# Even mixer: stick-breaking heads reworked into head pairs with late and first bank phases, with a new pacing scheme for the top-k and modulation side work

A Trainium2 kernel in Tile, reviewed for correctness before it was run.

## The reference

~~~python
import math
import jax
import jax.numpy as jnp
from jax import lax
import numpy as np
D_MODEL = 1024
BATCH = 1
SEQ = 512
DEPTH = 2
HEAD_DIM = 64
BLOCK_Q = 128
ROPE_THETA = 10000.0
LN_EPS = 1e-5
N_SB_HEADS = D_MODEL // (2 * HEAD_DIM)
N_DSA_HEADS = D_MODEL // (2 * HEAD_DIM)
N_IDX_HEADS = 4
IDX_DIM = 64
DSA_TOPK_MAX = 256
N_DIFF_HEADS = D_MODEL // (2 * HEAD_DIM)
DIFF_DIM = HEAD_DIM
D_FF = ((-(-8 * D_MODEL // 3)) + 255) // 256 * 256
SB_W = N_SB_HEADS * HEAD_DIM
DSA_W = N_DSA_HEADS * HEAD_DIM
EVEN_SPLITS = (SB_W, SB_W, SB_W, DSA_W, HEAD_DIM, HEAD_DIM, N_IDX_HEADS * IDX_DIM, IDX_DIM, N_IDX_HEADS)
EVEN_IN = sum(EVEN_SPLITS)
EVEN_OUT = SB_W + DSA_W
DIFF_W = N_DIFF_HEADS * 2 * DIFF_DIM
N_EVEN = (DEPTH + 1) // 2
N_ODD = DEPTH // 2
ALPHA = (2 * DEPTH) ** 0.25
BETA = (8 * DEPTH) ** -0.25
kernel_name = 'hybrid_sb_dsa_diff_block'
F32 = jnp.float32
def layer_norm(x, g, b):
    x32 = x.astype(F32)
    mu = jnp.mean(x32, axis=-1, keepdims=True)
    var = jnp.mean(jnp.square(x32 - mu), axis=-1, keepdims=True)
    return ((x32 - mu) * lax.rsqrt(var + LN_EPS) * g.astype(F32) + b.astype(F32)).astype(x.dtype)
def rms_norm(x, g):
    x32 = x.astype(F32)
    ms = jnp.mean(jnp.square(x32), axis=-1, keepdims=True)
    return (x32 * lax.rsqrt(ms + LN_EPS) * g.astype(F32)).astype(x.dtype)
def rope_tables(positions, dim):
    inv = ROPE_THETA ** (-jnp.arange(0, dim, 2, dtype=F32) / dim)
    ang = positions.astype(F32)[..., None] * inv
    return jnp.cos(ang)[:, :, None, :], jnp.sin(ang)[:, :, None, :]
def apply_rope(t, cos, sin):
    t32 = t.astype(F32)
    half = t.shape[-1] // 2
    t1, t2 = t32[..., :half], t32[..., half:]
    return jnp.concatenate([t1 * cos - t2 * sin, t2 * cos + t1 * sin], axis=-1).astype(t.dtype)
def to_blocks(t):
    b, s = t.shape[:2]
    return t.reshape((b, s // BLOCK_Q, BLOCK_Q) + t.shape[2:]).swapaxes(0, 1)
def from_blocks(o):
    nb, b, bq = o.shape[:3]
    return o.swapaxes(0, 1).reshape((b, nb * bq) + o.shape[3:])
def stick_breaking_attention(q, k, v):
    s_len, d = q.shape[1], q.shape[-1]
    scale = d ** -0.5
    key_pos = jnp.arange(s_len)
    def block(args):
        qb, start = args
        z = jnp.einsum('bqhd,bshd->bhqs', qb, k, preferred_element_type=F32) * scale
        qpos = start + jnp.arange(BLOCK_Q)
        past = key_pos[None, :] < qpos[:, None]
        log_keep = jnp.where(past, jax.nn.log_sigmoid(-z), 0.0)
        suffix = lax.cumsum(log_keep, axis=3, reverse=True) - log_keep
        w = jnp.where(past, jnp.exp(jax.nn.log_sigmoid(z) + suffix), 0.0)
        return jnp.einsum('bhqs,bshd->bqhd', w.astype(v.dtype), v)
    starts = jnp.arange(s_len // BLOCK_Q) * BLOCK_Q
    return from_blocks(lax.map(block, (to_blocks(q), starts)))
def dsa_attention(q, k, v, q_idx, k_idx, w_idx):
    s_len, d = q.shape[1], q.shape[-1]
    topk = min(DSA_TOPK_MAX, s_len // 4)
    key_pos = jnp.arange(s_len)
    gather = jax.vmap(lambda t, i: t[i])
    def block(args):
        qb, qib, wb, start = args
        qpos = start + jnp.arange(BLOCK_Q)
        causal = key_pos[None, :] <= qpos[:, None]
        logits = jnp.einsum('bqhe,bse->bhqs', qib, k_idx, preferred_element_type=F32) * IDX_DIM ** -0.5
        score = jnp.einsum('bhqs,bqh->bqs', jax.nn.relu(logits), wb.astype(F32))
        score = jnp.where(causal[None], score, -jnp.inf)
        _, sel = lax.top_k(score, topk)
        valid = sel <= qpos[None, :, None]
        kg = gather(k, sel)
        vg = gather(v, sel)
        s = jnp.einsum('bqhd,bqkd->bhqk', qb, kg, preferred_element_type=F32) * d ** -0.5
        s = jnp.where(valid[:, None], s, -jnp.inf)
        p = jax.nn.softmax(s, axis=-1)
        return jnp.einsum('bhqk,bqkd->bqhd', p.astype(vg.dtype), vg)
    starts = jnp.arange(s_len // BLOCK_Q) * BLOCK_Q
    return from_blocks(lax.map(block, (to_blocks(q), to_blocks(q_idx), to_blocks(w_idx), starts)))
def diff_attention(q, k, v, lam):
    s_len, d = q.shape[1], q.shape[-1]
    key_pos = jnp.arange(s_len)
    def block(args):
        qb, start = args
        qpos = start + jnp.arange(BLOCK_Q)
        causal = key_pos[None, :] <= qpos[:, None]
        s = jnp.einsum('bqhcd,bshcd->bhcqs', qb, k, preferred_element_type=F32) * d ** -0.5
        p = jax.nn.softmax(jnp.where(causal, s, -jnp.inf), axis=-1)
        a = p[:, :, 0] - lam * p[:, :, 1]
        return jnp.einsum('bhqs,bshe->bqhe', a.astype(v.dtype), v)
    starts = jnp.arange(s_len // BLOCK_Q) * BLOCK_Q
    return from_blocks(lax.map(block, (to_blocks(q), starts)))
def even_mixer(h, cos, sin, w_in, w_out):
    b, s, _ = h.shape
    idx, acc = [], 0
    for width in EVEN_SPLITS[:-1]:
        acc += width
        idx.append(acc)
    q_sb, k_sb, v_sb, q_dsa, k_dsa, v_dsa, q_ix, k_ix, w_ix = jnp.split(h @ w_in, idx, axis=-1)
    o_sb = stick_breaking_attention(q_sb.reshape(b, s, N_SB_HEADS, HEAD_DIM),
                                    k_sb.reshape(b, s, N_SB_HEADS, HEAD_DIM),
                                    v_sb.reshape(b, s, N_SB_HEADS, HEAD_DIM))
    o_dsa = dsa_attention(apply_rope(q_dsa.reshape(b, s, N_DSA_HEADS, HEAD_DIM), cos, sin),
                          apply_rope(k_dsa[:, :, None], cos, sin)[:, :, 0],
                          v_dsa,
                          apply_rope(q_ix.reshape(b, s, N_IDX_HEADS, IDX_DIM), cos, sin),
                          apply_rope(k_ix[:, :, None], cos, sin)[:, :, 0],
                          w_ix * N_IDX_HEADS ** -0.5)
    o = jnp.concatenate([o_sb.reshape(b, s, SB_W), o_dsa.reshape(b, s, DSA_W)], axis=-1)
    return o @ w_out
def odd_mixer(h, cos, sin, w_in, lam_q1, lam_k1, lam_q2, lam_k2, subln_g, w_out, lambda_init):
    b, s, _ = h.shape
    q, k, v = jnp.split(h @ w_in, 3, axis=-1)
    q = apply_rope(q.reshape(b, s, 2 * N_DIFF_HEADS, DIFF_DIM), cos, sin).reshape(b, s, N_DIFF_HEADS, 2, DIFF_DIM)
    k = apply_rope(k.reshape(b, s, 2 * N_DIFF_HEADS, DIFF_DIM), cos, sin).reshape(b, s, N_DIFF_HEADS, 2, DIFF_DIM)
    v = v.reshape(b, s, N_DIFF_HEADS, 2 * DIFF_DIM)
    lam = (jnp.exp(jnp.sum(lam_q1.astype(F32) * lam_k1.astype(F32)))
           - jnp.exp(jnp.sum(lam_q2.astype(F32) * lam_k2.astype(F32))) + lambda_init)
    o = diff_attention(q, k, v, lam)
    o = rms_norm(o, subln_g) * (1.0 - lambda_init)
    return o.reshape(b, s, DIFF_W) @ w_out
def swiglu(h, w_gate, w_up, w_down):
    return (jax.nn.silu(h @ w_gate) * (h @ w_up)) @ w_down
def setup_inputs(seed: int = 0) -> dict:
    key = jax.random.key(seed)
    ks = jax.random.split(key, 24)
    def nrm(i, shape, scale):
        return jax.random.normal(ks[i], shape, F32) * scale
    return {
        'x': nrm(0, (BATCH, SEQ, D_MODEL), 1.0),
        'c': nrm(1, (BATCH, D_MODEL), 1.0),
        'positions': jnp.broadcast_to(jnp.arange(SEQ, dtype=jnp.int32), (BATCH, SEQ)),
        'w_mod': nrm(2, (DEPTH, D_MODEL, 6 * D_MODEL), 0.1 * D_MODEL ** -0.5),
        'b_mod': nrm(3, (DEPTH, 6 * D_MODEL), 0.01),
        'w_in_even': nrm(4, (N_EVEN, D_MODEL, EVEN_IN), D_MODEL ** -0.5),
        'w_out_even': nrm(5, (N_EVEN, EVEN_OUT, D_MODEL), BETA * EVEN_OUT ** -0.5),
        'w_in_odd': nrm(6, (N_ODD, D_MODEL, 3 * DIFF_W), D_MODEL ** -0.5),
        'lam_q1': nrm(7, (N_ODD, DIFF_DIM), 0.1),
        'lam_k1': nrm(8, (N_ODD, DIFF_DIM), 0.1),
        'lam_q2': nrm(9, (N_ODD, DIFF_DIM), 0.1),
        'lam_k2': nrm(10, (N_ODD, DIFF_DIM), 0.1),
        'subln_g': 1.0 + nrm(11, (N_ODD, 2 * DIFF_DIM), 0.02),
        'w_out_odd': nrm(12, (N_ODD, DIFF_W, D_MODEL), BETA * DIFF_W ** -0.5),
        'ln_mix_g': 1.0 + nrm(13, (DEPTH, D_MODEL), 0.02),
        'ln_mix_b': nrm(14, (DEPTH, D_MODEL), 0.02),
        'w_gate': nrm(15, (DEPTH, D_MODEL, D_FF), D_MODEL ** -0.5),
        'w_up': nrm(16, (DEPTH, D_MODEL, D_FF), D_MODEL ** -0.5),
        'w_down': nrm(17, (DEPTH, D_FF, D_MODEL), BETA * D_FF ** -0.5),
        'ln_ffn_g': 1.0 + nrm(18, (DEPTH, D_MODEL), 0.02),
        'ln_ffn_b': nrm(19, (DEPTH, D_MODEL), 0.02),
    }
def reference(x, c, positions, w_mod, b_mod, w_in_even, w_out_even, w_in_odd, lam_q1, lam_k1,
              lam_q2, lam_k2, subln_g, w_out_odd, ln_mix_g, ln_mix_b, w_gate, w_up, w_down,
              ln_ffn_g, ln_ffn_b):
    cos, sin = rope_tables(positions, HEAD_DIM)
    mod = jnp.einsum('bd,ldm->lbm', jax.nn.silu(c), w_mod) + b_mod[:, None, :]
    for i in range(DEPTH):
        sh_m, sc_m, g_m, sh_f, sc_f, g_f = [t[:, None, :] for t in jnp.split(mod[i], 6, axis=-1)]
        h = x * (1.0 + sc_m) + sh_m
        if i % 2 == 0:
            y = even_mixer(h, cos, sin, w_in_even[i // 2], w_out_even[i // 2])
        else:
            j = i // 2
            lambda_init = 0.8 - 0.6 * math.exp(-0.3 * i)
            y = odd_mixer(h, cos, sin, w_in_odd[j], lam_q1[j], lam_k1[j], lam_q2[j], lam_k2[j],
                          subln_g[j], w_out_odd[j], lambda_init)
        x = layer_norm(ALPHA * x + (1.0 + g_m) * y, ln_mix_g[i], ln_mix_b[i])
        h = x * (1.0 + sc_f) + sh_f
        y = swiglu(h, w_gate[i], w_up[i], w_down[i])
        x = layer_norm(ALPHA * x + (1.0 + g_f) * y, ln_ffn_g[i], ln_ffn_b[i])
    return x
_drawn_inputs = setup_inputs
def setup_inputs(seed=0):
    import zlib
    import numpy as np
    out = dict(_drawn_inputs(seed))
    spreads = {}
    factors = {'b_mod': 3.051,
     'lam_q1': 33.536,
     'lam_k1': 52.408,
     'lam_q2': 26.441,
     'lam_k2': 41.327,
     'subln_g': 23.43}
    for name, (base, spread) in spreads.items():
        noise = np.random.default_rng([zlib.crc32(name.encode()), seed]).standard_normal(out[name].shape)
        drawn = base * np.exp(spread * noise) if base else spread * noise
        out[name] = jnp.asarray(drawn.astype(out[name].dtype))
    for name, factor in factors.items():
        out[name] = (out[name] * factor).astype(out[name].dtype)
    return out
~~~

## The kernel before

This version passed the check below.

Parts that the change does not touch are left out, as marked.

~~~python
import math
from contextlib import ExitStack, nullcontext
import concourse.bass as bass
import concourse.tile as tile
from concourse import mybir
from concourse._compat import with_exitstack
F32 = mybir.dt.float32
F32R = mybir.dt.float32r
I32 = mybir.dt.int32
AF = mybir.ActivationFunctionType
OP = mybir.AluOpType
AX = mybir.AxisListType
PSUM = bass.MemoryType.PSUM
P = 128
S = 512
D = 1024
KT = D // P
EPS = 1e-5
ALPHA = 4.0 ** 0.25
NEG = -1e30
TAKEN = -3e38
LAMBDA_INIT = 0.8 - 0.6 * math.exp(-0.3)
TURN_AT = 6
SB_FILL = 1.0
DSA_FILL = 0.65
DIFF_FILL = 1.3
L1 = 2
TAIL1 = 1
TAIL2 = 1
LEAD1 = 2
LEAD2 = 3
ODD0 = 3
L2 = 3
SEGS = [(0, 6), (6, 6), (12, 6), (18, 4)]
HALF = [slice(0, S), slice(S, 2 * S)]
HALVES = [(0, 256), (256, 256)]
TWO_PI_A = 6.28125
TWO_PI_B = 0.0019350051879882812
TWO_PI_C = 3.019916050561733e-07
ROUND = 12582912.0
@with_exitstack
def hybrid_kernel(ctx, tc, x, c, positions, w_mod, b_mod, w_in_even, w_out_even, w_in_odd,
                  lam_q1, lam_k1, lam_q2, lam_k2, subln_g, w_out_odd, ln_mix_g, ln_mix_b,
                  w_gate, w_up, w_down, ln_ffn_g, ln_ffn_b, cst, out):
    nc = tc.nc
    pe, act, dve, pool, sp = nc.tensor, nc.scalar, nc.vector, nc.gpsimd, nc.sync
    cp = ctx.enter_context(tc.tile_pool(name="cp", bufs=1))
    sb = ctx.enter_context(tc.tile_pool(name="sb", bufs=1))
    ps = ctx.enter_context(tc.tile_pool(name="ps", bufs=1, space=PSUM))
    def T(tag, shape, dt, bufs, name=None):
        return sb.tile(shape, dt, tag=tag, name=name or tag, bufs=bufs)
    def acc(name="pp"):
        return ps.tile([P, S], F32, tag="pp", name=name, bufs=2)
    def bank(name="z"):
        return ps.tile([P, S], F32, tag="z", name=name, bufs=6)
    def wd(name, dt=F32):
        return T("wd", [P, S], dt, 5, name)
    def ab(name, dt=F32, n=1280):
        return T("ab", [P, 1280], dt, 5, name)[:, :n]
    def r1(name, dt=F32):
        return T("r1", [P, S], dt, 24, name)
    def raw(name="raw"):
        return T("raw", [P, 2048], F32, 2, name)
    ct = cp.tile([P, P + 2], F32, name="ct")
    crow = cp.tile([KT, P], F32, name="crow")
# ... lines 66 to 68 left out
    inv_col, sign_col = ct[:, P:P + 1], ct[:, P + 1:P + 2]
    pos_i = wd("pos_i", I32)
    sp.dma_start(pos_i, bass.AP(tensor=positions.tensor, offset=positions.offset, ap=[[0, P], [1, S]]))
    vr1 = wd("vr1")
    sp.dma_start(vr1[:96, :P], b_mod.rearrange("l (k p) -> (l k) p", p=P))
    xa = [cp.tile([P, D], F32, name=f"xa{b}") for b in range(4)]
    vr2 = T("wm", [P, S], F32, 3, "vr2")
    for i, v in enumerate((ln_mix_g, ln_mix_b, ln_ffn_g, ln_ffn_b)):
        pool.dma_start(vr2[16 * i:16 * i + 16, :P], v.rearrange("l (k p) -> (l k) p", p=P))
    pool.dma_start(vr2[64:65, :P], subln_g)
    ct2 = T("wm", [P, S], F32, 3, "ct2")
    cst_r = cp.tile([P, 4, P], F32R, name="cst_r")
    ident_r, negtri_r, negones_r, bias_sb_r = (cst_r[:, i, :] for i in range(4))
    bias_c = cp.tile([P, S], F32, name="bias_c")
    ones_m = cp.tile([P, 32], F32, name="ones_m")
    dve.memset(ones_m, 1.0)
    mhalf = cp.tile([P, 32], F32, name="mhalf")
    dve.memset(mhalf, -0.5)
    cols1 = cp.tile([P, 96], F32, name="cols1")
    cols2 = cp.tile([P, 65], F32, name="cols2")
    sc_bc = cp.tile([P, KT, 32], F32, name="sc_bc")
    silu_c = cp.tile([P, KT], F32, name="silu_c")
    pv = bank("pv")
    pe.transpose(pv[:, :KT], crow, ident[:KT, :KT])
    act.activation(silu_c, pv[:, :KT], AF.Silu)
    dve.tensor_copy(sc_bc, silu_c.unsqueeze(2).to_broadcast([P, KT, 32]))
    pv = bank("pv")
    pe.transpose(pv[:, :96], vr1[:96, :P], ident[:96, :96])
    dve.tensor_copy(cols1, pv[:, :96])
    def late_consts():
        pv = bank("pv")
        pe.transpose(pv[:, :65], vr2[:65, :P], ident[:65, :65])
        dve.tensor_copy(cols2, pv[:, :65])
        dve.tensor_copy(ident_r, ident)
        dve.tensor_copy(cst_r[:, 1:4, :].rearrange("p a b -> p (a b)"), ct2[:, :3 * P])
        dve.memset(bias_c[:, :3 * P], 0.0)
        dve.tensor_copy(bias_c[:, 3 * P:], ct2[:, 3 * P:4 * P])
    modc = cp.tile([P, 2, 48], F32, name="modc")
    def mod_cols(pm, n, dst, bias):
        s = wd("mods")[:, :n]
        dve.transpose(s, pm)
        dve.tensor_add(dst, s.rearrange("p (m e) -> p m e", e=32)[:, :, 0], bias)
    def quads(t):
        return t.rearrange("k (m q p) -> k q m p", q=4, p=32)
    der = cp.tile([P, 18, KT], F32, name="der")
    def mod_load(m):
        w = w_mod[0].rearrange("(k p) (j c) -> p k j c", p=P, j=6)
        ts = []
        for k0 in (0, 4):
            t = ab("wm", n=D).rearrange("p (j k c) -> p j k c", j=2, k=4)
            ts.append(t)
            for j in range(2):
                sp.dma_start(t[:, j], w[:, k0:k0 + 4, j, P * m:P * m + P])
        return ts
    def mod_start(m, ts):
        pm = bank("pm")[:, :64]
        for k in range(KT):
            v = ts[k // 4][:, :, k % 4, :]
            for q in range(4):
                pe.matmul(pm[32 * q:32 * q + 32, :].rearrange("a (j p) -> a j p", j=2), lhsT=sc_bc[:, k, :],
                          rhs=v[:, :, 32 * q:32 * q + 32], start=(k == 0), stop=(k == KT - 1), skip_group_check=True)
        s = wd("mods")[:, :64]
        dve.transpose(s, pm)
        pair = lambda t: t.rearrange("p (j m) -> p j m", j=2)[:, :, m]
        dve.tensor_add(pair(modc[:, 0, 0:16]), s.rearrange("p (j e) -> p j e", j=2)[:, :, 0], pair(cols1[:, 0:16]))
        norm_done["mod"] = dve.tensor_scalar(der[:, 12, m:m + 1], modc[:, 0, 8 + m:9 + m], 1.0, None, op0=OP.add).ins
    def h_turn(m):
        px = bank("px")
        for b in range(4):
            pe.transpose(px[:, P * b:P * b + P], xa[b][:, P * m:P * m + P], ident)
        return px
    def h_start(m, px):
        t = r1("xt")
        s1, s2 = der[:, 12, m:m + 1], modc[:, 0, m:m + 1]
        act.activation(hh[m], px, AF.Identity, scale=s1, bias=s2)
        dve.tensor_scalar(t, px, s1, s2, op0=OP.mult, op1=OP.add)
        norm_done["h"] = dve.tensor_tensor(hl[m], t, hh[m], op=OP.subtract).ins
    def row_of(v, name, t=None):
        if t is None:
            t = T("row", [P, D], F32, 2, name)
        sp.dma_start(t, bass.AP(tensor=v.tensor, offset=v.offset, ap=[[0, P], [1, D]]))
        return t
    rows = {}
    def mod_side(l, i, wide=False):
        if i in (2, 5):
            rows[l, i] = row_of(b_mod[l, D * i:D * i + D], "grow")
        def load(h, k0, n):
            t = (ab("wm", n=D) if wide else T("wm", [P, S], F32, 3, "wm")).rearrange("p (k c) -> p k c", c=S)
            c0 = D * i + S * h
            sp.dma_start(t, w_mod[l, P * k0:P * k0 + P * n, c0:c0 + S].rearrange("(k p) c -> p k c", p=P))
            return t
        n = 2 if wide else 1
        todo = [(h, k0) for h in range(2) for k0 in range(0, KT, n)]
        ahead = []
        for h in range(2):
            a = T("wm", [P, S], F32, 3, "macc")
            for k0 in range(0, KT, n):
                while todo and len(ahead) < (2 if wide else 1):
                    ahead.append(load(*todo.pop(0), n))
                t = ahead.pop(0)
                for k in range(n):
                    with after_norm("use" if "use" in norm_done else "dve"):
                        if k0 + k == 0:
                            dve.tensor_scalar(a, t[:, k, :], silu_c[:, 0:1], None, op0=OP.mult)
                        else:
                            dve.scalar_tensor_tensor(a, t[:, k, :], silu_c[:, k0 + k:k0 + k + 1], a, op0=OP.mult, op1=OP.add)
                    yield
            if wide:
                yield
            pm = (bank if wide else acc)("pm")
            if i in (2, 5):
                r = rows[l, i][:, S * h:S * h + S]
                ah, al = (T("wm", [P, S], F32R, 3, n) if wide else wd(n, F32R) for n in ("mh", "ml"))
                act.activation(ah, a, AF.Copy)
                dve.tensor_tensor(al, a, ah, op=OP.subtract)
                pe.matmul(pm, lhsT=negones_r, rhs=ah, start=True, stop=False)
                pe.matmul(pm, lhsT=negones_r, rhs=al, start=False, stop=True)
                if not wide:
                    t = wd("pmc")
                    act.activation(t, pm, AF.Copy)
                    pm = t
                dve.scalar_tensor_tensor(r, r, 1.0, pm, op0=OP.add, op1=OP.subtract)
            else:
                for q in range(4):
                    pe.matmul(pm[32 * q:32 * q + 32, :P].rearrange("a (m p) -> a m p", p=32), lhsT=ones_m, rhs=quads(a)[:, q],
                              start=True, stop=True, skip_group_check=True)
                j = 8 * i + 4 * h
                if not wide:
                    t = wd("pmc")
                    act.activation(t[:, :P], pm[:, :P], AF.Copy)
                    pm = t
                mod_cols(pm[:, :P], P, modc[:, l, j:j + 4], cols1[:, 48 * l + j:48 * l + j + 4])
    def mcol(l, i):
        return modc[:, l, 8 * i:8 * i + 8]
    def drain(*gens):
        for g in gens:
            for _ in g:
                pass
    made, filling = set(), [None]
    def need(*tiles):
        while not all(id(t) in made for t in tiles):
            next(filling[0])
    def weave(main, fill, ratio):
        owed = 0.0
        filling[0] = fill
        for cost in main:
            owed += cost * ratio
            while owed > 0:
                got = next(fill, None)
                if got is None:
                    break
                owed -= got
    def chain(*gens):
        for g in gens:
            yield from g
    def beside(main, side, every):
        for i, cost in enumerate(main):
            if i % every == every - 1:
                next(side, None)
            yield cost
    norm_done = {}
    def after_norm(e):
        return tc.issue_after(norm_done[e]) if e in norm_done else nullcontext()
    low = [dve]
    def low_on(*engines):
        low[:] = engines
    def split_w(src):
        n = src.shape[1] * src.shape[2]
        oh, ol = (T(t, [P, 1024], F32R, 4)[:, :n].rearrange("p (k m) -> p k m", m=src.shape[2]) for t in ("wh", "wl"))
        act.activation(oh, src, AF.Copy)
        e = low.pop(0)
        low.append(e)
        with after_norm("dve"):
            e.tensor_tensor(ol, src, oh, op=OP.subtract)
        return oh, ol
    def split_first(src):
# ... lines 245 to 247 left out
        for k0 in range(0, nk, per):
            wh, wl = (r1(t, F32R).rearrange("p (k m) -> p k m", m=m) for t in ("fh", "fl"))
            act.activation(wh, src[:, k0:k0 + per, :], AF.Copy)
            with after_norm("mix"):
                dve.tensor_tensor(wl, src[:, k0:k0 + per, :], wh, op=OP.subtract)
            out += [(wh[:, j, :], wl[:, j, :]) for j in range(per)]
        return out
# ... lines 255 to 257 left out
    def mm3(o, a, b, start, stop):
        (ah, al), (bh, bl) = a, b
        pe.matmul(o, lhsT=ah, rhs=bh, start=start, stop=False, skip_group_check=True)
        pe.matmul(o, lhsT=ah, rhs=bl, start=False, stop=False, skip_group_check=True)
        pe.matmul(o, lhsT=al, rhs=bh, start=False, stop=stop, skip_group_check=True)
    hh, hl = [None] * KT, [None] * KT
    def new_h():
        for m in range(KT):
            hh[m] = T("hh", [P, S], F32R, KT)
            hl[m] = T("hl", [P, S], F32R, KT)
    def hk(k, cs):
        return hh[k][:, cs], hl[k][:, cs]
    ALL = slice(0, S)
    def load_cols(w, c0, n):
        t = raw()[:, :KT * n].rearrange("p (k m) -> p k m", m=n)
        sp.dma_start(t, w[:, c0:c0 + n].rearrange("(k p) m -> p k m", p=P))
        return t
    def col_tiles(w, c0, uses):
        for i in range(0, len(uses), 2):
            t = load_cols(w, c0 + P * i, 2 * P)
            for j in range(2):
                yield t[:, :, P * j:P * j + P], uses[i + j]
    def dense(tiles, ahead=False):
        later, tiles = None, iter(tiles)
        def fetch():
# ... lines 283 to 306 left out
    def dense_first(tiles, halves, before=None, split=None):
# ... lines 308 to 320 left out
        for _, use, o, n in group:
            later = use(o)
            if later:
                later()
    def proj_tokens(w, c0, evac, parts=((0, 1, 2, 3),), split=None):
        ws = []
        for kk in range(0, KT, 4):
# ... lines 328 to 342 left out
    cos_t = cp.tile([P, S], F32, name="cos_t")
    sin_t = cp.tile([P, S], F32, name="sin_t")
# ... lines 345 to 364 left out
    def rope_sines():
# ... lines 366 to 368 left out
        with tc.issue_after(last.ins):
            act.preload_act_table_set("natural_log_exp_and_others")
    def rope(dst, scale):
        def use(o):
            q = wd("rq")
# ... lines 374 to 381 left out
        return use
    def keep(dst, scale=1.0):
        def use(o):
            act.activation(dst, o, AF.Copy, scale=scale)
            made.add(id(dst))
        return use
    def partial(o, b, cs, grow, first):
        if grow is None:
            dve.tensor_tensor(xa[b][:, cs], xa[b][:, cs], o, op=OP.add)
# ... lines 391 to 397 left out
    def ln_cols(i, g, b, sc, sh):
        G, B = der[:, 2 * i, :], der[:, 2 * i + 1, :]
# ... lines 400 to 416 left out
    def turn(bs, cols, g, bb):
        G, B = cols
# ... lines 419 to 454 left out
    def rows_w(w, k0, nk, h):
        t = raw()[:, :nk * S].rearrange("p (k m) -> p k m", m=S)
        sp.dma_start(t, w[P * k0:P * k0 + P * nk, S * h:S * h + S].rearrange("(k p) m -> p k m", p=P))
        return t
    def down(w, k0, ops, grow, first):
        nk = len(ops)
        for h in range(2):
# ... lines 462 to 472 left out
            for b in range(4):
                partial(os[b], b, HALF[h], grow, first)
    def down_beside(w, k0, ops, grow, first):
        for h in range(2):
            t = rows_w(w, k0, 4, h)
# ... lines 478 to 485 left out
    def down_lead(w, k0, ops, lead=4, gate=None):
# ... lines 487 to 503 left out
        return ws, os
    def down_last(w, k0, ops, grow, after, lead=0, fold=False):
        ws, os = down_lead(w, k0, ops, lead, grow if fold else None)
        for b in range(4):
# ... lines 508 to 552 left out
    W = w_in_even[0]
# ... lines 554 to 556 left out
    vd = cp.tile([P, 4, 64], F32, name="vd")
    wix = cp.tile([P, 4, 4], F32, name="wix")
# ... lines 559 to 576 left out
    def key_and(dst, n, name):
        def use(o):
            a = beside_k[name] = ab(name, n=S)
            act.activation(a[:64 + n, :], o[:64 + n, :], AF.Copy)
            t = wd("rt")
            for p0 in (0, 32):
                sp.dma_start(t[p0:p0 + 32, :], a[p0 ^ 32:(p0 ^ 32) + 32, :])
            dve.tensor_tensor(t[:64, :], t[:64, :], sin_t[:64, :], op=OP.mult)
            q = wd("rq")
            pool.tensor_tensor(q[:64, :], a[:64, :], cos_t[:64, :], op=OP.mult)
            dve.tensor_tensor(dst[:64, :], q[:64, :], t[:64, :], op=OP.add)
            sp.dma_start(dst[64:, :], dst[:64, :])
            made.add(id(dst))
        return use
    def first_products():
        tiles = [(tk, key_and(kd, 64, "kv")), (ti, key_and(kix, 4, "kw")), (tq[:, :, 0:P], rope(qix[0], 0.125)),
                 (tq[:, :, P:256], rope(qix[1], 0.125)), (tqs, keep(qk_sb[0][0], 0.125)), (tks, keep(qk_sb[0][1]))]
        group = []
        for i, (src, use) in enumerate(tiles):
            n = src.shape[-1]
            if i < 4:
                ws = [[T(t, [P, 1024], F32R, 4)[:, :KT * n].rearrange("p (k m) -> p k m", m=n) for t in ("wh", "wl")]]
            else:
                ws = [[r1(t, F32R).rearrange("p (k m) -> p k m", m=n) for t in ("fh", "fl")] for _ in range(2)]
            group.append((src, use, ws, (acc if i < 2 else bank)("pf"), n))
        def split_part(k0, k1):
            for src, _, ws, _, _ in group:
                wh, wl = ws[k0 // 4 if len(ws) > 1 else 0]
                e = slice(k0 % wh.shape[1], k0 % wh.shape[1] + k1 - k0)
                act.activation(wh[:, e, :], src[:, k0:k1, :], AF.Copy)
                dve.tensor_tensor(wl[:, e, :], src[:, k0:k1, :], wh[:, e, :], op=OP.subtract)
        tables = rope_tables()
        mod_start(0, mts[0])
        split_part(0, 2)
        h_start(0, h_turn(0))
        for k in range(KT):
            if k in (1, 3):
                split_part(k + 1, 2 * k + 2)
            if k >= 4:
                with after_norm("h"):
                    for _ in range(4):
                        next(tables, None)
            if k == KT - 1:
                drain(tables)
                rope_sines()
            for i, (src, use, ws, o, n) in enumerate(group):
                if i == 0 and k < KT - 1:
                    mod_start(k + 1, mts[k + 1])
                    h_start(k + 1, h_turn(k + 1))
                wh, wl = ws[k // 4 if len(ws) > 1 else 0]
                kk = k % wh.shape[1]
                mm3(o[:n], (wh[:, kk, :], wl[:, kk, :]), hk(k, ALL), k == 0, k == KT - 1)
# ... lines 629 to 636 left out
    def index_scores():
        pv = bank("pv")
        for b in range(4):
            pe.transpose(pv[:, 64 * b:64 * b + 64], beside_k["kv"][64:, P * b:P * b + P], ident[64:, 64:])
            pe.transpose(pv[:, 256 + 4 * b:260 + 4 * b], beside_k["kw"][64:68, P * b:P * b + P], ident[64:68, 64:68])
        act.activation(vd.rearrange("p b m -> p (b m)"), pv[:, :256], AF.Copy)
        dve.tensor_scalar(wix.rearrange("p b m -> p (b m)"), pv[:, 256:272], 0.5, None, op0=OP.mult)
        yield 0.7
        for i in range(3, 0, -1):
            n = P * (i + 1)
            sc = r1("score")[:, :n]
            scores[i] = sc
            dve.memset(sc[:, :P * i], 0.0)
            dve.tensor_copy(sc[:, P * i:], bias_c[:, 3 * P:])
            for hd in range(4):
                pb = 64 * (hd % 2)
                o = bank("ix")[:, :n]
                pe.matmul(o, lhsT=qix[hd // 2][pb:pb + 64, P * i:P * i + P], rhs=kix[pb:pb + 64, :n], start=True, stop=True)
                t = wd("ixr")[:, :n]
                act.activation(t, o, AF.Relu)
                dve.scalar_tensor_tensor(sc, t, wix[:, i, hd:hd + 1], sc, op0=OP.mult, op1=OP.add)
                if hd % 2:
                    yield
    def top_keys():
        for i in range(3, 0, -1):
            sc = scores[i]
            for r in range(16):
                top = T("top8", [P, 8], F32, 2)
                dve.max(out=top, in_=sc)
                dve.match_replace(out=sc, in_to_replace=top, in_values=sc, imm_value=TAKEN)
                yield
            mb = r1("maskb")[:, :P * (i + 1)]
            dve.tensor_scalar(mb, sc, -2e38, NEG, op0=OP.is_ge, op1=OP.mult)
            maskb[i] = mb
    v_sb = [None] * 4
    def evac_v(b, o):
        v_sb[b] = r1("v_sb")
        act.activation(v_sb[b], o, AF.Copy)
    oT = [None] * 8
    def put_o(hp, o):
        a, b = r1("o_h", F32R), r1("o_l", F32R)
        if hp < 7:
            t = wd("ot")
            act.activation(t, o, AF.Copy)
            act.activation(a, t, AF.Copy)
            pool.tensor_tensor(b, t, a, op=OP.subtract)
        else:
            act.activation(a, o, AF.Copy)
            dve.tensor_tensor(b, o, a, op=OP.subtract)
        oT[hp] = (a, b)
    STRIP = ((0, 0, 0, 512), (1, 0, 512, 384), (2, 0, 1024, 256), (1, 384, 896, 128))
    SPAN = ((0, 0, 512), (1, 512, 1024), (2, 1024, 1280))
    def sb_heads(qk):
        Z, WT = {}, {}
        def scores_of(h):
            q, k = qk[h // 2]
            need(q, k)
            pb = 64 * (h % 2)
            z = Z[h] = [bank("za"), bank("zb"), bank("zc")]
            for s, (i, f, _, n) in enumerate(STRIP):
                pe.matmul(z[i][:, f:f + n], lhsT=k[pb:pb + 64, P * s:P * s + P], rhs=q[pb:pb + 64, P * s:S],
                          start=(f == 0), stop=False, skip_group_check=True)
                pe.matmul(z[i][:, f:f + P], lhsT=ident_r, rhs=bias_sb_r, start=False, stop=True, skip_group_check=True)
            hi, lo = ab("hi", F32R), ab("lo", F32R)
            for i, a, b in SPAN:
                zi, e, l = z[i][:, :b - a], slice(a, b), wd("l")[:, :b - a]
                act.activation(l, zi, AF.Abs)
                act.activation(l, l, AF.Exp, scale=-1.0)
                act.activation(l, l, AF.Ln, bias=1.0)
                dve.scalar_tensor_tensor(l, zi, 0.0, l, op0=OP.max, op1=OP.add)
                dve.tensor_copy(hi[:, e], l)
                pool.tensor_tensor(lo[:, e], l, hi[:, e], op=OP.subtract)
            WT[h] = hi, lo
            return 4.3 if h > 5 else 2.3
        def suffix(h):
            z, (hi, lo) = Z[h], WT[h]
            for s in (0, 1, 3, 2):
                i, f, _, n = STRIP[s]
                for s2 in range(s, 4):
                    _, _, c2, n2 = STRIP[s2]
                    for op in (hi, lo):
                        pe.matmul(z[i][:, f + n - n2:f + n], lhsT=negtri_r if s2 == s else negones_r,
                                  rhs=op[:, c2:c2 + n2], start=False, stop=True, skip_group_check=True)
            w = ab("w")
            for i, a, b in SPAN:
                act.activation(w[:, a:b], z[i][:, :b - a], AF.Exp)
            WT[h] = w
            return 2.1
        def mix(hp):
            o = Z[2 * hp + 1][0]
            for s, (_, _, c0, n) in enumerate(STRIP):
                for j in range(2):
                    h = 2 * hp + j
                    pe.matmul(o[64 * j:64 * j + 64, S - n:S], lhsT=v_sb[s][:, 64 * h:64 * h + 64], rhs=WT[h][:, c0:c0 + n],
                              start=(s == 0), stop=(s == 3), skip_group_check=True)
            put_o(hp, o)
            return 2.1
        yield scores_of(0)
        yield scores_of(1)
        for hp in range(4):
            yield suffix(2 * hp)
            if hp < 3:
                yield scores_of(2 * hp + 2)
            yield suffix(2 * hp + 1)
            yield mix(hp)
            if hp < 3:
                yield scores_of(2 * hp + 3)
    turned = [None]
    def masked(e, nm, z, m):
        dve.tensor_tensor_reduce(out=e, in0=z, in1=m, scale=-1.0, scalar=3e38, op0=OP.add, op1=OP.min, accum_out=nm)
    def both_scores(zs, q, k, cs, n):
        terms = ((0, 0), (0, 1), (1, 0))
        for g, (a, b) in enumerate(terms):
            for j, z in enumerate(zs):
                own = slice(64 * j, 64 * j + 64)
                pe.matmul(z, lhsT=q[a][own, cs], rhs=k[b][own, :n], start=(g == 0), stop=(g == 2), skip_group_check=True)
    def transposed(e, i, eng):
        n = P * (i + 1)
        t = bank("tp")
        for s in range(i + 1):
            turned[0] = pe.transpose(t[:, P * s:P * s + P], e[:, P * s:P * s + P], ident).ins
        a = wd("pt")
        if eng is act:
            act.activation(a[:, :n], t[:, :n], AF.Copy)
        else:
            eng.tensor_copy(a[:, :n], t[:, :n])
        return a
    def pipeline(units, stages, tail):
        st = [{} for _ in units]
        last = max(lag for _, lag in stages)
        for t in range(len(units) + last):
            for f, lag in stages:
                u = t - lag
                if 0 <= u < len(units):
                    yield f(units[u], st[u])
            if t >= len(units) - 1:
                yield tail
    def dsa_heads(qd, kd):
        O, Q, K = {}, {}, []
        def halves_of(hp):
            need(kd, qd[hp])
            if not K:
                K.extend((r1("kd_h", F32R), r1("kd_l", F32R)))
                act.activation(K[0], kd, AF.Copy)
                dve.tensor_tensor(K[1], kd, K[0], op=OP.subtract)
            Q[hp] = r1("qd_h", F32R), r1("qd_l", F32R)
            act.activation(Q[hp][0], qd[hp], AF.Copy)
            dve.tensor_tensor(Q[hp][1], qd[hp], Q[hp][0], op=OP.subtract)
        def one(u, st):
            hp, i = u
            if hp == 0 and i == 0:
                halves_of(0)
            if i == 2 and hp < 3:
                halves_of(hp + 1)
            n = P * (i + 1)
            e = ab("e", n=1024)
            es = st["e"] = [e[:, S * j:S * j + n] for j in range(2)]
            ss, rr = T("ss", [P, 2], F32, 8), T("rr", [P, 2], F32, 8)
            zs = [bank("zq")[:, :n] for _ in range(2)]
            both_scores(zs, Q[hp], K, slice(P * i, P * i + P), n)
            for j, z in enumerate(zs):
                nm = T("nm", [P, 1], F32, 8)
                masked(es[j], nm, z, maskb[i])
                act.activation(es[j], es[j], AF.Exp, scale=-1.0, bias=nm, accum_out=ss[:, j:j + 1])
            dve.reciprocal(rr, ss)
            for j in range(2):
                dve.tensor_scalar(es[j], es[j], rr[:, j:j + 1], None, op0=OP.mult)
            return 0.34 * (i + 1)
        def two(u, st):
            hp, i = u
            st["t"] = [transposed(st["e"][j], i, act if i > 1 else dve) for j in range(2)]
            return 0.22 * (i + 1)
        def three(u, st):
            hp, i = u
            if hp not in O:
                O[hp] = bank("o_dsa")
            o = O[hp]
            for s in range(i + 1):
                for j in range(2):
                    pe.matmul(o[64 * j:64 * j + 64, P * i:P * i + P], lhsT=vd[:, s, :], rhs=st["t"][j][:, P * s:P * s + P],
                              start=(s == 0), stop=(s == i), skip_group_check=True)
            if i == 3:
                put_o(4 + hp, o)
            return 0.3 * (i + 1)
        yield from pipeline([(hp, i) for hp in range(4) for i in range(4)], ((one, 0), (two, L1), (three, L1 + 1)), TAIL1)
    qk_sb += [(r1("q_sb"), r1("k_sb")) for _ in range(3)]
    def even_rest():
        def qk_tiles():
            for hp in range(1, 4):
                if hp < 3:
                    t = [load_cols(W, c0 + P * hp, P * hp) for c0 in (0, 512)]
                js = slice(P * (hp == 3), P * (hp == 3) + P)
                yield t[0][:, :, js], keep(qk_sb[hp][0], 0.125)
                yield t[1][:, :, js], keep(qk_sb[hp][1])
        yield from dense(chain(qk_tiles(), col_tiles(W, 1536, [rope(q, 0.125) for q in qd])), True)
    def late(n, g):
        for _ in range(n):
            yield
        yield from g
    topk = late(2, chain(index_scores(), top_keys()))
    drain(beside(proj_tokens(W, 1024, evac_v), topk, 1))
    rest = beside(even_rest(), topk, 1)
    got_rows = []
    def mods_even():
        yield from mod_side(0, 2)
        got_rows.append(0)
        yield from mod_side(0, 3)
        yield from mod_side(0, 4)
    mods0 = mods_even()
    rest = beside(rest, mods0, 4)
    weave(beside(sb_heads(qk_sb), mods0, 1), rest, SB_FILL)
    for _ in topk:
        pass
    def even_fill(rest):
        yield from rest
        while not got_rows:
            next(mods0)
        yield from beside(down_beside(w_out_even[0], 0, oT[:4], rows[0, 2], True), mods0, 2)
        drain(mods0)
    rest = even_fill(rest)
    weave(dsa_heads(qd, kd), rest, DSA_FILL)
    drain(rest)
    cols = ln_cols(0, cols2[:, 0:8], cols2[:, 16:24], mcol(0, 4), mcol(0, 3))
    drain(down_last(w_out_even[0], 4, oT[4:], rows[0, 2], norm_to_h(cols, ln_mix_g[0], ln_mix_b[0]), LEAD1))
    cols1c = []
    def mods_ffn0():
        yield from mod_side(0, 5, True)
        yield from mod_side(1, 0, True)
        yield from mod_side(1, 1, True)
        yield from mod_side(1, 3, True)
        yield from mod_side(1, 4, True)
        yield from mod_side(1, 2, True)
    mods = mods_ffn0()
    def after_ffn0(blk, stage):
        if not cols1c:
            drain(mods)
            cols1c.append(norm_to_h(ln_cols(1, cols2[:, 32:40], cols2[:, 48:56], mcol(1, 1), mcol(1, 0)), ln_ffn_g[0], ln_ffn_b[0]))
        cols1c[0](blk, stage)
    drain(beside(ffn(0, lambda: rows[0, 5], after_ffn0), late(10, mods), 4))
    W = w_in_odd[0]
    lam = cp.tile([P, 8], F32, name="lam")
    lam_in = wd("lam_in")[:, :256].rearrange("p (a b) -> p a b", b=64)
    for i, v in enumerate((lam_q1, lam_k1, lam_q2, lam_k2)):
        sp.dma_start(lam_in[:, i, :], bass.AP(tensor=v.tensor, offset=v.offset, ap=[[0, P], [1, 64]]))
    for i in range(2):
        pr = wd("lam_p")[:, :64]
        dve.tensor_tensor(pr, lam_in[:, 2 * i, :], lam_in[:, 2 * i + 1, :], op=OP.mult)
        dve.tensor_reduce(lam[:, i:i + 1], pr, axis=AX.X, op=OP.add)
        act.activation(lam[:, 2 + i:3 + i], lam[:, i:i + 1], AF.Exp)
    dve.tensor_tensor(lam[:, 4:5], lam[:, 2:3], lam[:, 3:4], op=OP.subtract)
    dve.tensor_scalar(lam[:, 5:6], lam[:, 4:5], LAMBDA_INIT, None, op0=OP.add)
    dve.tensor_scalar(lam[:, 6:7], lam[:, 5:6], -1.0, None, op0=OP.mult)
    lam_n = lam[:, 6:7]
    sub_g = cp.tile([P, 1], F32, name="sub_g")
    dve.tensor_scalar(sub_g, cols2[:, 64:65], 1.0 - LAMBDA_INIT, None, op0=OP.mult)
    v_od = {}
    def evac_vo(h2):
        def evac(b, o):
            v_od[b, h2] = r1("v_od")
            act.activation(v_od[b, h2], o, AF.Copy)
        return evac
    drain(proj_tokens(W, 2048, evac_vo(0), ((0, 1), (2, 3)), split_first))
    drain(proj_tokens(W, 2048 + S, evac_vo(1)))
    def diff_heads(qk):
        O, Q, SS = {}, {}, {}
        def parts_of(h):
            need(*qk[h])
            Q[h] = []
            for tag, x in zip(("wh", "wl"), qk[h]):
                t = T(tag, [P, 1024], F32R, 4)
                act.activation(t[:, :S], x, AF.Copy)
                pool.tensor_tensor(t[:, S:], x, t[:, :S], op=OP.subtract)
                Q[h].append((t[:, :S], t[:, S:]))
        def one(u, st):
            h, i = u
# ... lines 912 to 915 left out
            n = P * (i + 1)
            e = ab("e", n=1024)
            es = [e[:, S * j:S * j + n] for j in range(2)]
            if i == 0:
                SS[h] = T("ss", [P, 2, 4], F32, 8)
            ss, cc = SS[h], T("rr", [P, 2], F32, 8)
            zs = [bank("zq")[:, :n] for _ in range(2)]
            both_scores(zs, *Q[h], slice(P * i, P * i + P), n)
            for j, z in enumerate(zs):
                nm = T("nm", [P, 1], F32, 8)
                masked(es[j], nm, z, bias_c[:, S - n:])
                if j == 0:
                    dve.tensor_scalar(nm, nm, -9.0 * math.log(2.0), None, op0=OP.add)
                act.activation(es[j], es[j], AF.Exp, scale=-1.0, bias=nm, accum_out=ss[:, j, i:i + 1])
            dve.reciprocal(cc[:, 0:1], ss[:, 1, i:i + 1])
            dve.tensor_scalar(cc[:, 1:2], cc[:, 0:1], ss[:, 0, i:i + 1], lam_n, op0=OP.mult, op1=OP.mult)
            dve.scalar_tensor_tensor(es[0], es[1], cc[:, 1:2], es[0], op0=OP.mult, op1=OP.add)
            st["e"] = es[0]
            return 0.3 * (i + 1) + 0.1
        def two(u, st):
# ... lines 936 to 938 left out
        def three(u, st):
            h, i = u
            if h not in O:
                O[h] = bank("o_df")
            o = O[h]
            for s in range(i + 1):
                pe.matmul(o[:, P * i:P * i + P], lhsT=st["t"][:, P * s:P * s + P], rhs=v_od[s, h // 4][:, P * (h % 4):P * (h % 4) + P],
                          start=(s == 0), stop=(s == i), skip_group_check=True)
            if i == 3:
# ... lines 948 to 1033 left out
_INS = ['x', 'c', 'positions', 'w_mod', 'b_mod', 'w_in_even', 'w_out_even', 'w_in_odd', 'lam_q1', 'lam_k1',
        'lam_q2', 'lam_k2', 'subln_g', 'w_out_odd', 'ln_mix_g', 'ln_mix_b', 'w_gate', 'w_up', 'w_down',
        'ln_ffn_g', 'ln_ffn_b']
def shape_constants():
# ... lines 1038 to 1048 left out
    a[:, P] = np.tile(inv, 4)
# ... lines 1050 to 1053 left out
def kernel(**inputs):
# ... lines 1055 to 1059 left out
    for name in _INS:
        a = _np.ascontiguousarray(inputs[name])
        arrays[f"in_{name}_dram"] = a
        args.append(nc.dram_tensor(f"in_{name}_dram", a.shape, mybir.dt.from_np(a.dtype), kind="ExternalInput").ap())
    a = shape_constants()
    arrays["in_cst_dram"] = a
    args.append(nc.dram_tensor("in_cst_dram", a.shape, F32, kind="ExternalInput").ap())
    args.append(nc.dram_tensor("out_0_dram", (1, S, D), F32, kind="ExternalOutput").ap())
# ... lines 1068 to 1072 left out
~~~

## The change

The stick-breaking attention now handles both heads of a pair together. Key blocks 1 to 3 go through scores, suffix sums and exponentials before block 0, so that the six score banks empty in two phases and the PE has work between them. The top-k rounds and modulation sums become one side stream, metered by `give` and `paced` from both the attention and the projection fill. Copies and subtractions move from DVE to ACT and GpSimd, and `mod_side` yields between its sum, its split and its matmuls so that no engine waits on a fresh result.

~~~diff
--- before.py
+++ after.py
@@ -21,8 +21,10 @@
 TAKEN = -3e38
 LAMBDA_INIT = 0.8 - 0.6 * math.exp(-0.3)
 TURN_AT = 6
 SB_FILL = 1.0
+SIDE = 0.65
+SB_COST = (6.2, 3.0, 2.8, 1.0)
 DSA_FILL = 0.65
 DIFF_FILL = 1.3
 L1 = 2
 TAIL1 = 1
@@ -172,16 +174,19 @@
                             dve.tensor_scalar(a, t[:, k, :], silu_c[:, 0:1], None, op0=OP.mult)
                         else:
                             dve.scalar_tensor_tensor(a, t[:, k, :], silu_c[:, k0 + k:k0 + k + 1], a, op0=OP.mult, op1=OP.add)
                     yield
-            if wide:
-                yield
+            yield
+            if i in (2, 5):
+                ah, al = (T("wm", [P, S], F32R, 3, n) if wide else wd(n, F32R) for n in ("mh", "ml"))
+                act.activation(ah, a, AF.Copy)
+                dve.tensor_tensor(al, a, ah, op=OP.subtract)
+                if not wide:
+                    yield
+                    yield
             pm = (bank if wide else acc)("pm")
             if i in (2, 5):
                 r = rows[l, i][:, S * h:S * h + S]
-                ah, al = (T("wm", [P, S], F32R, 3, n) if wide else wd(n, F32R) for n in ("mh", "ml"))
-                act.activation(ah, a, AF.Copy)
-                dve.tensor_tensor(al, a, ah, op=OP.subtract)
                 pe.matmul(pm, lhsT=negones_r, rhs=ah, start=True, stop=False)
                 pe.matmul(pm, lhsT=negones_r, rhs=al, start=False, stop=True)
                 if not wide:
                     t = wd("pmc")
@@ -663,9 +668,9 @@
             for r in range(16):
                 top = T("top8", [P, 8], F32, 2)
                 dve.max(out=top, in_=sc)
                 dve.match_replace(out=sc, in_to_replace=top, in_values=sc, imm_value=TAKEN)
-                yield
+                yield 0.27 * (i + 1) + 0.28
             mb = r1("maskb")[:, :P * (i + 1)]
             dve.tensor_scalar(mb, sc, -2e38, NEG, op0=OP.is_ge, op1=OP.mult)
             maskb[i] = mb
     v_sb = [None] * 4
@@ -686,62 +691,98 @@
         oT[hp] = (a, b)
     STRIP = ((0, 0, 0, 512), (1, 0, 512, 384), (2, 0, 1024, 256), (1, 384, 896, 128))
     SPAN = ((0, 0, 512), (1, 512, 1024), (2, 1024, 1280))
     def sb_heads(qk):
-        Z, WT = {}, {}
-        def scores_of(h):
-            q, k = qk[h // 2]
+        Z, HL, W, todo = {}, {}, {}, []
+        def cast():
+            hi, lo, l = todo.pop(0)
+            act.activation(hi, l, AF.Copy)
+            pool.tensor_tensor(lo, l, hi, op=OP.subtract)
+        def scores_of(hp, banks):
+            q, k = qk[hp]
             need(q, k)
-            pb = 64 * (h % 2)
-            z = Z[h] = [bank("za"), bank("zb"), bank("zc")]
-            for s, (i, f, _, n) in enumerate(STRIP):
-                pe.matmul(z[i][:, f:f + n], lhsT=k[pb:pb + 64, P * s:P * s + P], rhs=q[pb:pb + 64, P * s:S],
-                          start=(f == 0), stop=False, skip_group_check=True)
-                pe.matmul(z[i][:, f:f + P], lhsT=ident_r, rhs=bias_sb_r, start=False, stop=True, skip_group_check=True)
-            hi, lo = ab("hi", F32R), ab("lo", F32R)
-            for i, a, b in SPAN:
-                zi, e, l = z[i][:, :b - a], slice(a, b), wd("l")[:, :b - a]
-                act.activation(l, zi, AF.Abs)
-                act.activation(l, l, AF.Exp, scale=-1.0)
-                act.activation(l, l, AF.Ln, bias=1.0)
-                dve.scalar_tensor_tensor(l, zi, 0.0, l, op0=OP.max, op1=OP.add)
-                dve.tensor_copy(hi[:, e], l)
-                pool.tensor_tensor(lo[:, e], l, hi[:, e], op=OP.subtract)
-            WT[h] = hi, lo
-            return 4.3 if h > 5 else 2.3
-        def suffix(h):
-            z, (hi, lo) = Z[h], WT[h]
-            for s in (0, 1, 3, 2):
-                i, f, _, n = STRIP[s]
-                for s2 in range(s, 4):
-                    _, _, c2, n2 = STRIP[s2]
-                    for op in (hi, lo):
-                        pe.matmul(z[i][:, f + n - n2:f + n], lhsT=negtri_r if s2 == s else negones_r,
-                                  rhs=op[:, c2:c2 + n2], start=False, stop=True, skip_group_check=True)
-            w = ab("w")
-            for i, a, b in SPAN:
-                act.activation(w[:, a:b], z[i][:, :b - a], AF.Exp)
-            WT[h] = w
-            return 2.1
+            for i in banks:
+                for j in range(2):
+                    Z[hp, i, j] = bank("z" + "abc"[i])
+            strips = [(s, *STRIP[s]) for s in (1, 3, 2, 0) if STRIP[s][0] in banks]
+            for s, i, f, _, n in strips:
+                for j in range(2):
+                    own = slice(64 * j, 64 * j + 64)
+                    pe.matmul(Z[hp, i, j][:, f:f + n], lhsT=k[own, P * s:P * s + P], rhs=q[own, P * s:S],
+                              start=(f == 0), stop=False, skip_group_check=True)
+            for s, i, f, _, n in strips:
+                for j in range(2):
+                    pe.matmul(Z[hp, i, j][:, f:f + P], lhsT=ident_r, rhs=bias_sb_r, start=False, stop=True, skip_group_check=True)
+            for j in range(2):
+                if (hp, j) not in HL:
+                    HL[hp, j] = ab("hi", F32R), ab("lo", F32R)
+                hi, lo = HL[hp, j]
+                for i, a, b in SPAN:
+                    if i in banks:
+                        zi, e, l = Z[hp, i, j][:, :b - a], slice(a, b), wd("l")[:, :b - a]
+                        act.activation(l, zi, AF.Abs)
+                        act.activation(l, l, AF.Exp, scale=-1.0)
+                        act.activation(l, l, AF.Ln, bias=1.0)
+                        dve.scalar_tensor_tensor(l, zi, 0.0, l, op0=OP.max, op1=OP.add)
+                        todo.append((hi[:, e], lo[:, e], l))
+                        if len(todo) > 1:
+                            cast()
+            if todo:
+                cast()
+        def weights_of(hp, j, a, b):
+            part = a >= S
+            if (hp, j, part) not in W:
+                if j == 0:
+                    w = ab("w")
+                    W[hp, j, 0], W[hp, j, 1] = w[:, :S], w[:, S:]
+                elif part:
+                    W[hp, j, part] = T("row", [P, D], F32, 2, "w")
+                else:
+                    W[hp, j, part] = r1("w")
+            return W[hp, j, part][:, a - S * part:b - S * part]
+        def suffix(hp, banks):
+            for j in range(2):
+                hl = HL[hp, j]
+                for s in (0, 1, 3, 2):
+                    i, f, _, n = STRIP[s]
+                    if i not in banks:
+                        continue
+                    for s2 in range(s, 4):
+                        _, _, c2, n2 = STRIP[s2]
+                        for op in hl:
+                            pe.matmul(Z[hp, i, j][:, f + n - n2:f + n], lhsT=negtri_r if s2 == s else negones_r,
+                                      rhs=op[:, c2:c2 + n2], start=False, stop=True, skip_group_check=True)
+                for i, a, b in SPAN:
+                    if i in banks:
+                        act.activation(weights_of(hp, j, a, b), Z[hp, i, j][:, :b - a], AF.Exp)
         def mix(hp):
-            o = Z[2 * hp + 1][0]
+            o = Z[hp, 0, 1]
             for s, (_, _, c0, n) in enumerate(STRIP):
                 for j in range(2):
                     h = 2 * hp + j
-                    pe.matmul(o[64 * j:64 * j + 64, S - n:S], lhsT=v_sb[s][:, 64 * h:64 * h + 64], rhs=WT[h][:, c0:c0 + n],
+                    pe.matmul(o[64 * j:64 * j + 64, S - n:S], lhsT=v_sb[s][:, 64 * h:64 * h + 64], rhs=weights_of(hp, j, c0, c0 + n),
                               start=(s == 0), stop=(s == 3), skip_group_check=True)
             put_o(hp, o)
-            return 2.1
-        yield scores_of(0)
-        yield scores_of(1)
+        late, first = (1, 2), (0,)
+        scores_of(0, late)
+        scores_of(0, first)
+        yield SB_COST[0]
         for hp in range(4):
-            yield suffix(2 * hp)
+            suffix(hp, late)
+            give(1.7)
+            yield SB_COST[1]
+            suffix(hp, first)
+            give(1.7)
+            yield SB_COST[2]
+            mix(hp)
             if hp < 3:
-                yield scores_of(2 * hp + 2)
-            yield suffix(2 * hp + 1)
-            yield mix(hp)
-            if hp < 3:
-                yield scores_of(2 * hp + 3)
+                give(1.8)
+                scores_of(hp + 1, late)
+                give(1.8)
+                yield SB_COST[3]
+                scores_of(hp + 1, first)
+                give(1.2)
+                yield SB_COST[0]
     turned = [None]
     def masked(e, nm, z, m):
         dve.tensor_tensor_reduce(out=e, in0=z, in1=m, scale=-1.0, scalar=3e38, op0=OP.add, op1=OP.min, accum_out=nm)
     def both_scores(zs, q, k, cs, n):
@@ -799,9 +840,9 @@
                 masked(es[j], nm, z, maskb[i])
                 act.activation(es[j], es[j], AF.Exp, scale=-1.0, bias=nm, accum_out=ss[:, j:j + 1])
             dve.reciprocal(rr, ss)
             for j in range(2):
-                dve.tensor_scalar(es[j], es[j], rr[:, j:j + 1], None, op0=OP.mult)
+                pool.tensor_scalar(es[j], es[j], rr[:, j:j + 1], None, op0=OP.mult)
             return 0.34 * (i + 1)
         def two(u, st):
             hp, i = u
             st["t"] = [transposed(st["e"][j], i, act if i > 1 else dve) for j in range(2)]
@@ -834,25 +875,49 @@
             yield
         yield from g
     topk = late(2, chain(index_scores(), top_keys()))
     drain(beside(proj_tokens(W, 1024, evac_v), topk, 1))
-    rest = beside(even_rest(), topk, 1)
     got_rows = []
     def mods_even():
         yield from mod_side(0, 2)
         got_rows.append(0)
         yield from mod_side(0, 3)
         yield from mod_side(0, 4)
     mods0 = mods_even()
-    rest = beside(rest, mods0, 4)
-    weave(beside(sb_heads(qk_sb), mods0, 1), rest, SB_FILL)
+    def sums():
+        for n, cost in enumerate(topk):
+            yield cost or 1.5
+            if n % 3 == 2:
+                next(mods0, None)
+                yield 0.85
+        for _ in range(4):
+            next(mods0, None)
+            yield 0.85
+    for _ in range(2):
+        next(topk)
+    owed, side = [0.0], sums()
+    def give(time):
+        owed[0] += time
+        while owed[0] > 0:
+            got = next(side, None)
+            if got is None:
+                break
+            owed[0] -= got
+    def paced(main, rate):
+        for cost in main:
+            give(cost * rate)
+            yield cost
+    rest = paced(even_rest(), SIDE)
+    low_on(pool)
+    weave(sb_heads(qk_sb), rest, SB_FILL)
+    low_on(dve)
     for _ in topk:
         pass
     def even_fill(rest):
         yield from rest
         while not got_rows:
             next(mods0)
-        yield from beside(down_beside(w_out_even[0], 0, oT[:4], rows[0, 2], True), mods0, 2)
+        yield from beside(down_beside(w_out_even[0], 0, oT[:4], rows[0, 2], True), mods0, 1)
         drain(mods0)
     rest = even_fill(rest)
     weave(dsa_heads(qd, kd), rest, DSA_FILL)
     drain(rest)
~~~

## The check

The check is the build for the chip, then a run in the instruction-level simulator with its race detector on. The run must end, and the outputs must be finite and agree with the reference within bounds. The ways it can end:

A. it passes
B. a data race: two accesses to the same memory (SBUF, PSUM or DRAM) that nothing orders, a PSUM bank conflict among them
C. a semaphore race: a wait that different increments can meet, or an increment or clear that is not ordered with a wait and can change what the wait sees
D. deadlock or hang: instructions wait on each other for ever, whether the build finds the cycle, the simulator stops, or the run times out
E. NaN or inf turns up in an output or on the way
F. wrong values: finite, but they differ from the reference by more than the check allows
G. a read of memory that was never written or still holds another tile's data, or an access out of bounds
H. the build refuses the kernel: no space, an operand or instruction that the hardware rules do not allow, or a check of the builder such as low-precision accumulation
I. the chip stops the program with an error

## The review, before the run

**Score banks (tag `z`, 6 slots).** `scores_of(hp, late)` takes four banks and `scores_of(hp, first)` takes two. The four are last read by the Exp in `suffix(hp, late)`. Of the other two, one ends in `suffix(hp, first)` and one in `put_o`. `scores_of(hp + 1, late)` comes after `mix(hp)`, so at most six are live. The fill ran beside six held banks before this change too, and non-wide `mod_side` uses `acc`.

`for _ in range(2): next(topk)` pushes the index scores forward. If some `ix` banks still fall after this point, they wait for `suffix(0, late)`. That step needs none of the tiles queued behind them.

**PSUM flags.** In bank 1 the order is now s=1 (start), s=3 (no start, columns 384–511), then the two bias adds. Strip 3 meets clear bits and overwrites. The biases then accumulate. The heads of a pair use different row halves but different banks. `mix` restarts `Z[hp, 0, 1]` after its Exp read, which Tile orders.

**Suffix operands.** Late strips 1, 3 and 2 read only columns 512–1279 of hi/lo, all written by the late phase. Strip 0 reads everything, after both phases. `todo` is empty at the end of each `scores_of`, so no cast is left over.

**Weights.** For j=0, one `ab` tile is split at 512. For j=1, columns 512–1279 go to a `row` tile at 0–767 and columns 0–511 to `r1`. `mix` reads c0 = 0, 512, 1024 and 896, each inside one part and fully written by the SPAN Exps.

**Slots.**
- `ab` (5): hi and lo for two heads plus `w` make exactly five. All end by `mix(hp)`, before the next pair's first write.
- `row` (2): `rows[0, 2]` stays live until `down_last`. Each pair's `w` needs the other slot and frees it at `mix`.
- `r1` (24): assuming the omitted `kd` and `qd` use this tag, three scores, one mask in transition, `kd`, four `v_sb`, the remaining q/k, four `qd`, the finished outputs and one `w` come to about 20–22.
- `wm` (3): the accumulator plus rotating loads, as before.
- `pp` (2): `pm` is copied out at once, as before.

**Least trusted: `wd` (5).** `mh` and `ml` now stay live across two yields. In program order a rope pair (`rq`, `rt`) and two `l` tiles can fall in that window, which makes six. The sixth write can still proceed. `cast()` of the previous `l` does not depend on the new one, and its hi/lo slots come from earlier work, so that slot frees. The matmuls on `mh`/`ml` need only a `pp` slot. Any rope evacuation they wait behind can also get its `wd` tile once the `l` tiles drain. In the DSA phase, four `pt` tiles plus `mh` and `ml` resolve through `three`, whose matmuls take no `wd` tile. No cycle was found.

**Generators.** `need` advances `rest`, which may call `give` and advance `side`. `side` calls neither of them back, so nothing re-enters. `sums` handles None costs with `cost or 1.5`. `paced` needs numeric costs from `even_rest`, and `weave` already subtracts those. Draining `topk` outside `sums` only ends its loop. `mods0` gets about 20 steps from `sums`, against 22 for `mod_side(0, 2)`. `while not got_rows` supplies the rest, and `drain(mods0)` finishes before `ln_cols`. The local `late` and `W` in `sb_heads` shadow the outer names only there. Wide `mod_side` keeps its yield count.

**Engines and numerics.** `act.activation(hi, l, AF.Copy)` writes F32R as `split_w` does. `low_on(pool)` puts an SBUF-only subtract on GpSimd. The DSA `pool.tensor_scalar` reads only SBUF, namely `es` and `rr`, so the rule against GpSimd touching PSUM (the Trainium skill, "PSUM — Partial Sum Buffer") is kept. Same-tile hazards belong to Tile. The arithmetic is the same, apart from the engine that rounds.

Chances: A 0.82, B 0.02, C 0.01, D 0.07, E 0.01, F 0.02, G 0.02, H 0.03, I 0.00

Forecast: A

## The result

The version passed the check. It also gave the right result on a Trainium2 chip.

## Which parts matter

Each of these was run through the same check:

- the change without its part at lines 176 to 183 (from `if wide:`) of the kernel before: passed the check

## Why

No run shows a fault, so what follows is the ordering and counting that make the riskiest places hold. One partial run is shown: with the `mod_side` part (from `if wide:`) left out, the change still passed. The moved split and extra yields are therefore neither harmful nor needed for correctness.

**Accumulation flags in the shared score bank.** Strips 1 and 3 share bank 1. `strips` takes the order `(1, 3, 2, 0)`, and `start=(f == 0)` is true only for strip 1 there. Strip 1 clears the written-bits of the whole bank. Strip 3 then finds clear bits at columns 384 to 511 and overwrites. The bias matmuls follow in a second loop and add. The zero-region rule is in the Trainium skill, "PSUM — Partial Sum Buffer". If strip 3 came before strip 1, strip 1's start would clear strip 3's bits, and strip 3's bias would replace its scores. On a chip the result would be finite wrong values (not run).

**Two-phase suffix.** The late phase reads hi/lo columns 512 to 1279 only, because strips 1, 2 and 3 start at 512, 1024 and 896. Strip 0 reads all columns and belongs to the first phase. Both phases' casts precede the suffix that needs them, thanks to the flush `if todo: cast()`. Without it, pair 0 would keep one entry after `scores_of(0, first)`: head 1, columns 0 to 511. `suffix(0, first)` would then read columns that no instruction had yet written (not run).

**Slots.** The count for a pair in `ab` is hi and lo for two heads plus one `w`, which is five of five. Head 1's weights therefore go to `T("row", [P, D], F32, 2, "w")` and `r1("w")`. With both heads' weights in `ab`, the sixth write would wait on hi/lo or `w` tiles whose last readers come later in the code. Whether that only stalls or hangs is not run. In `row`, `rows[0, 2]` holds one slot until `down_last`, and each pair's `w` uses the other until `mix(hp)`. `z` holds four late and two first banks, six of six. `mix` reuses `Z[hp, 0, 1]` after its Exp, and the next pair's banks are requested after `mix(hp)`.

**Weight views.** `W[hp, j, 0]` and a lookup with `part` equal to False are the same dictionary key in Python, as are 1 and True. The split at `S` fits all four strips: each strip's column range lies wholly below 512 or starts at 512 or above.

**Side stream.** `give` advances `side`, and `side` advances `topk` and `mods0`. Neither calls `need` or `give`, so no generator is re-entered. Any steps that pacing does not take are forced later: `for _ in topk: pass` before the DSA heads, `while not got_rows` before `rows[0, 2]` is used, and `drain(mods0)` before `ln_cols`. Pacing can therefore change the instruction order but cannot drop work.

**Engine moves.** `act.activation(hi, l, AF.Copy)` followed by a subtraction of the rounded `hi` still gives a high part and its remainder. The `pool.tensor_scalar` and the `low_on(pool)` subtraction touch SBUF only.

The evidence does not settle how much room `wd`, `r1` and `z` had to spare. It does not show how many top-k steps remain when `sb_heads` starts, since the body of `proj_tokens` is left out. No timing is shown either.

## On a chip

The result says that this version also gave the right result on a Trainium2 chip. What stays open is speed: GpSimd now does more SBUF work beside DVE, and the Trainium skill's "SBUF — State Buffer" page says the two can block each other on a shared port pair. No timing is shown.

## The review in hindsight

The forecast was right. What decided it was counting each tag to its limit: five `ab` tiles ("make exactly five"), six `z` banks, and one of two `row` slots beside `rows[0, 2]`. Noting the flag order s=1 before s=3 in bank 1 closed one route to wrong values. The remark that `todo` is empty at the end of each `scores_of` closed the route to unwritten hi/lo columns.

The place given least trust, `mh` and `ml` held in `wd` across two yields, fits the evidence. The change passes with that part and without it, so neither arrangement hangs. The partial run does not show how near the limit the part comes.

One statement was firmer than the printed code allows: "`mods0` gets about 20 steps from `sums`". That number depends on how many `topk` steps `proj_tokens` used, and its body is left out. The conclusion does not rest on it, because the review also named the loops that supply the missing steps.

## What to carry to other kernels

When several strips share a PSUM bank and the order of their matmuls changes, check that the matmul with `start` still comes first among those strips' matmuls in that bank, because it clears the written-bits of the whole bank in the quadrants it writes. When work is paired up, recount each tag's live tiles up to their last reader. When side work is moved to a new pacing scheme, find the loop that forces the remainder before each consumer. In a delayed write such as `todo`, check that it is flushed before the first reader.
